# A change to a kernel

A Trainium2 kernel in raw Bass. Each change is traced through the code before it is run; then its result is given, and at the end why.

## The inputs

From the reference program:

~~~python
D_MODEL = 1024
BATCH = 1
SEQ = 2048
DEPTH = 2
CHUNK = 64
D_MIX = D_MODEL
HEAD_DIM = 64
ATT_WIDTH = D_MIX // 2
ATT_HEADS = ATT_WIDTH // HEAD_DIM
ATT_KV_HEADS = ATT_HEADS // 4
ATT_GROUP = ATT_HEADS // ATT_KV_HEADS
KV_WIDTH = ATT_KV_HEADS * HEAD_DIM
WINDOW = 128
WINDOW_CHUNKS = WINDOW // CHUNK
POOL_WIDTH = D_MIX // 4
POOL_WINDOWS = (2, 4, 8, 16)
POOL_GROUPS = len(POOL_WINDOWS)
POOL_GROUP_DIM = POOL_WIDTH // POOL_GROUPS
RET_WIDTH = D_MIX // 4
RET_HEADS = RET_WIDTH // HEAD_DIM
ROPE_BASE = 10000.0
IN_SIZES = (ATT_WIDTH, KV_WIDTH, KV_WIDTH, POOL_WIDTH, RET_WIDTH, RET_WIDTH, RET_WIDTH, RET_WIDTH)
D_IN = sum(IN_SIZES)
IN_SPLITS = [int(s) for s in np.cumsum(IN_SIZES)[:-1]]
N_EXPERTS = 32
N_EXPERT_GROUPS = 8
EXPERTS_PER_GROUP = N_EXPERTS // N_EXPERT_GROUPS
TOP_K = 2
D_EXPERT = D_MODEL // 2
EPS = 1e-6
kernel_name = "hybrid_swa_pool_retention_grouped_moe"
_drawn_inputs = setup_inputs
def setup_inputs(seed: int = 0) -> dict:
    key = jax.random.key(seed)
    ks = jax.random.split(key, 16)
    f32 = jnp.float32
    n = lambda k, shape, sc: jax.random.normal(k, shape, f32) * sc
    return {
        "x": n(ks[0], (BATCH, SEQ, D_MODEL), 1.0),
        "norm_mix": 1.0 + n(ks[1], (DEPTH, D_MODEL), 0.1),
        "w_in": n(ks[2], (DEPTH, D_MODEL, D_IN), D_MODEL ** -0.5),
        "q_norm": 1.0 + n(ks[3], (DEPTH, HEAD_DIM), 0.1),
        "k_norm": 1.0 + n(ks[4], (DEPTH, HEAD_DIM), 0.1),
        "sinks": n(ks[5], (DEPTH, ATT_HEADS), 0.5),
        "pool_w": n(ks[6], (DEPTH, POOL_GROUPS, POOL_GROUP_DIM, POOL_GROUP_DIM), POOL_GROUP_DIM ** -0.5),
        "pool_scale": 1.0 + n(ks[7], (DEPTH, POOL_WIDTH), 0.1),
        "w_out": n(ks[8], (DEPTH, D_MIX, D_MODEL), 0.5 * D_MIX ** -0.5),
        "norm_ffn": 1.0 + n(ks[9], (DEPTH, D_MODEL), 0.1),
        "router_w": n(ks[10], (D_MODEL, N_EXPERTS), D_MODEL ** -0.5),
        "router_b": n(ks[11], (N_EXPERTS,), 0.01),
        "w_gate": n(ks[12], (DEPTH, N_EXPERTS, D_MODEL, D_EXPERT), D_MODEL ** -0.5),
        "w_up": n(ks[13], (DEPTH, N_EXPERTS, D_MODEL, D_EXPERT), D_MODEL ** -0.5),
        "w_down": n(ks[14], (DEPTH, N_EXPERTS, D_EXPERT, D_MODEL), 0.5 * D_EXPERT ** -0.5),
    }
def setup_inputs(seed=0):
    import zlib
    import numpy as np
    out = dict(_drawn_inputs(seed))
    spreads = {}
    factors = {'sinks': 6.636}
    for name, (base, spread) in spreads.items():
        noise = np.random.default_rng([zlib.crc32(name.encode()), seed]).standard_normal(out[name].shape)
        drawn = base * np.exp(spread * noise) if base else spread * noise
        out[name] = __import__('jax').numpy.asarray(drawn.astype(out[name].dtype))
    for name, factor in factors.items():
        out[name] = (out[name] * factor).astype(out[name].dtype)
    return out
~~~

## The kernel

This version passes the check below. Parts that the changes do not touch are left out, as marked.

~~~python
from contextlib import ExitStack
import numpy as np
import concourse.bass as bass
from concourse import mybir
P = 128
SEQ, D, DEPTH = 2048, 1024, 2
TILES = SEQ // P
DC = D // P
DIN = 2048
HD = 64
QW, KVW, UW, RW = 512, 128, 256, 256
Q0, K0, V0 = 0, QW, QW + KVW
U0 = V0 + KVW
RQ0 = U0 + UW
RV0, RG0 = RQ0 + 2 * RW, RQ0 + 3 * RW
NE, DE = 32, 512
# ... lines 17 to 38 left out
FACTORED = range(2, 14)
PRODS = 4 * WHOLE + 7 * len(FACTORED) + 4
ACT_OUTS = 4 * WHOLE + 4 * len(FACTORED) + 4
DVE_OUTS = 3 * len(FACTORED)
SLOTS = 4
FACTORED_BLOCKS = 7 * len(FACTORED)
# ... lines 45 to 108 left out
def small_parameters(norm_mix, norm_ffn, q_norm, k_norm, sinks, pool_w, pool_scale, router_w, router_b):
    both = lambda a: np.concatenate([a, a], 1)[:, :, None]
# ... lines 111 to 117 left out
    router = np.broadcast_to(by_quarters(router_w, 0).reshape(1, P, DC * NE), (DEPTH, P, DC * NE))
    bias = np.broadcast_to(router_b.reshape(1, 1, NE), (DEPTH, P, NE))
    return np.ascontiguousarray(np.concatenate(
        [np.repeat(norm_mix.reshape(DEPTH, 4, PIECE), 32, 1), per_chunk(norm_ffn), both(q_norm), both(k_norm), heads, maps,
         per_chunk(pool_scale), router, bias, by_quarters(norm_ffn, 1).reshape(DEPTH, P, DC)], 2))
def program(nc, x, small, w_in, w_out, w_gate, w_up, w_down, consts_d, rot_d, pads_d, out):
# ... lines 124 to 128 left out
    with ExitStack() as ctx:
# ... lines 130 to 133 left out
        bank = [ctx.enter_context(nc.psum_tensor(f"bank{i}", [P, 512], F32)) for i in range(8)]
        bA, bB, bC, bD, bE, bF, bIP0, bIP1 = bank
# ... lines 136 to 140 left out
        ident, before, ones, causal = (const(n) for n in ("ident", "before", "ones", "causal"))
# ... lines 142 to 187 left out
        ring = [wts[:, 2048 * k:2048 * k + 2048].rearrange("p (d c) -> p d c", d=4) for k in range(SLOTS)]
# ... lines 189 to 209 left out
        raw_uT, uT, sums, sums2 = (part("mix", 2 * (P + n)).rearrange("p (j n) -> p j n", j=2) for n in (0, 16, 16, 16))
# ... lines 211 to 235 left out
        ring_full = [sem(f"ring_full{k}") for k in range(SLOTS)]
        made_ready, made_stored = sem("made_ready"), [sem(f"made_stored{k}") for k in range(3)]
        prod_done, act_out, dve_out = sem("prod_done"), sem("act_out"), sem("dve_out")
# ... lines 239 to 255 left out
        neg_max, exp_done, probs_ready = sem("neg_max"), sem("exp_done"), sem("probs_ready")
        inner_ready, pe_h2T, h2T_ready, pe_router = sem("inner_ready"), sem("pe_h2T"), sem("h2T_ready"), sem("pe_router")
        pe_ykv, kvd_read, ysq_ready, z_ready = sem("pe_ykv"), sem("kvd_read"), sem("ysq_ready"), sem("z_ready")
        exp_gate, silu_ready, yc_ready = sem("exp_gate"), sem("silu_ready"), sem("yc_ready")
        pe_pT, pT_ready, maps_ready, pe_fold, fold_ready = sem("pe_pT"), sem("pT_ready"), sem("maps_ready"), sem("pe_fold"), sem("fold_ready")
        pe_uT, uT_ready, pool_ready = sem("pe_uT"), sem("uT_ready"), sem("pool_ready")
# ... lines 262 to 265 left out
        parts_read, exp_router, picks_ready, pe_rank = sem("parts_read"), sem("exp_router"), sem("picks_ready"), sem("pe_rank")
# ... lines 267 to 277 left out
        def gu_at(f, k, w):
            n = 2 * f + k
            return (bC, bD, bE)[n // 3][:, (n % 3) * w:(n % 3) * w + w]
# ... lines 281 to 294 left out
        def wait_alone(e, s, value):
            e.wait_ge(s, value)
            e.sem_inc(passed, 1)
# ... lines 298 to 304 left out
        def prod_of(l, s, j):
            return l * PRODS + 4 * WHOLE + (s - 2) * 7 + j + 1
# ... lines 307 to 318 left out
        def rows_of(t):
            return proj[0 if t == TILES - 1 else t % 4]
        def columns(t, n):
            return rows_of(t)[:, 512 * n:512 * n + 512]
# ... lines 323 to 328 left out
        def slot_full(l, k):
            return l * (BLOCKS // SLOTS * 16) + (k // SLOTS + 1) * 16
# ... lines 331 to 343 left out
        def _(e):
# ... lines 345 to 347 left out
            with e.Fori(0, DEPTH) as l:
# ... lines 349 to 398 left out
                def load_block(k):
                    j = k % 7
                    if k >= FACTORED_BLOCKS:
                        n, d = (k - FACTORED_BLOCKS) // 2, 4 * ((k - FACTORED_BLOCKS) % 2)
                    else:
                        n, d = 2 * (k // 7 % 2) + (j == 5), 4 * (j in (1, 5))
                    if k < FACTORED_BLOCKS and j in (2, 3, 4, 6):
                        i = k // 7 % 2 * 4 + {4: 0, 3: 1, 2: 2, 6: 3}[j]
                        src = wt[i * P:i * P + P, :]
                    else:
                        src = w_in[bass.ds(l, 1), n, :, d * 512:(d + 4) * 512].rearrange("o p c -> p (o c)")
                    e.dma_start(ring[k % SLOTS].rearrange("p d c -> p (d c)"), src).then_inc(ring_full[k % SLOTS], 16)
# ... lines 411 to 413 left out
                    e.dma_start(out[rows(s - 1), :], xr[1 - b]).then_inc(x_stored, 16)
                    if s < TILES - 1:
                        if s > 1:
                            wait_alone(e, h2T_ready, t0 - 1)
                        wait_alone(e, x_stored, t0 * 16)
                        for a in range(4):
                            e.dma_start(hq[32 * a:32 * a + 32, :].rearrange("p (g c) -> p g c", g=4),
                                        out[rows(s - 1), PIECE * a:PIECE * a + PIECE].rearrange("(g s) c -> s g c", g=4)).then_inc(hq_full, 16)
                def step(s, b, front, back, tail):
                    t0 = l * TILES + s
                    if s == TILES:
                        wait_alone(e, slots_written, (t0 - 2) * 32)
                        wait_alone(e, chosen_ready, l + 1)
                        chosen0 = e.value_load(chosen[0:1, 0:1], min_val=0, max_val=NE - 1)
                        e.dma_start(tab[:, 0, 0, :], table[bass.ds(e.snap(chosen0 * STRIDE), P), :]).then_inc(early_in, 16)
# ... lines 429 to 434 stand in the diff
                            wait_alone(e, rows0_in, h0 + 16)
                        e.dma_start(hrows[rows(s - 2), :], h2n if s <= TILES else hq).then_inc(h_stored, 16)
                    if front:
                        if tail:
                            wait_alone(e, rope_ready, t0 - 1)
                        e.dma_start(rt[b].rearrange("p n h d -> p (n h d)"), rot_d[rows(s), :]).then_inc(rt_full[b], 16)
                        if s == 0:
                            wait_alone(e, hT_ready, t0 + 1)
                            load_pieces(1)
                            load_x(xr[b], xr_full[b], s)
                            load_rest()
                            wait_alone(e, hT_ready, t0 + 2)
                            load_pieces(2)
                            for i in range(4):
                                store_made(i)
                            wait_alone(e, hT_ready, t0 + 3)
                            load_pieces(3)
                            for i in range(4, 8):
                                store_made(i)
                            clear()
                        if tail:
                            wait_alone(e, x_stored, (t0 - 1) * 16)
                            load_x(xr[b], xr_full[b], s)
                    if s == 1:
                        for k, n in enumerate((2, 3, 3)):
                            wait_alone(e, made_stored[k], (l + 1) * n * 16)
                        wait_alone(e, prod_done, whole_prod(l, 2, 1))
                        for k in range(SLOTS):
                            load_block(k)
# ... lines 464 to 470 stand in the diff
                        for n in range(2):
                            wait_alone(e, prod_done, whole_prod(l, TILES - 1, n))
                            for k in range(2):
                                load_block(FACTORED_BLOCKS + SLOTS + 2 * n + k)
                    if s + 4 < TILES:
                        wait_alone(e, hT_ready, t0 + 4)
                        load_pieces(s + 4)
                    if back and s != TILES - 1:
                        store_x(s, b)
                def load_weights(i, b, n=None):
                    for g in range(2):
                        for k, w in enumerate((w_gate, w_up)):
                            src = w[bass.ds(l, 1), bass.ds(i, 1), :, :].rearrange("o u (p d) f -> p (o u d) f", d=DC)
                            e.dma_start(wexp[:, b, g, k * 2048:(k + 1) * 2048].rearrange("p (d f) -> p d f", d=4),
                                        src[:, 4 * g:4 * g + 4, :]).then_inc(w_full[g][b], 16)
# ... lines 486 to 539 left out
        def _(e):
# ... lines 541 to 561 left out
            with e.Fori(0, DEPTH) as l:
                def step(s, b, front, back, tail):
                    t0 = l * TILES + s
                    o = 1 - b
                    if back:
# ... lines 567 to 570 left out
                    if front:
                        wait_columns(lambda on, n: wait_alone(e, on, n), l, s, 2)
                        wait_alone(e, rt_full[b], half_count(l, s, b))
                        src = rows_of(s)[:, RQ0:RQ0 + 512].rearrange("p (h k d) -> p h k d", h=8, k=2)
                        dst = rk.rearrange("p (h k d) -> p h k d", h=8, k=2)
                        cos, sin = rt[b][:, 0], rt[b][:, 1]
                        if back:
# ... lines 578 to 586 left out
                        if back:
                            wait_alone(e, pe_pv, t0)
                        wait_columns(lambda on, n: wait_alone(e, on, n), l, s, 1)
                        e.tensor_copy(v0w[b][0:64, :], rows_of(s)[0:64, V0:V0 + KVW])
                        e.drain()
                        e.tensor_copy(v0w[o][64:128, :], rows_of(s)[64:128, V0:V0 + KVW]).then_inc(vw_ready, 1)
# ... lines 593 to 598 left out
                        wait_alone(e, uT_ready, t0 + 1)
                        e.tensor_copy(uT[:, :, 16:], raw_uT)
# ... lines 601 to 626 left out
                    if tail:
# ... lines 628 to 699 left out
        def _(e):
# ... lines 701 to 706 left out
            with e.Fori(0, DEPTH) as l:
                a(warm[:, :], cst[:, 0:1], ACT.Copy)
# ... lines 709 to 717 left out
                def whole_columns(t, n):
                    e.wait_ge(prod_done, whole_prod(l, t, n))
                    a(columns(t, n), bIP[n % 2][:, :], ACT.Copy).then_inc(act_out, 1)
                def partial_columns(s, i):
                    n = 2 * (s % 2)
                    t, u = pair_of(s)
                    e.wait_ge(prod_done, prod_of(l, s, (0, 2, 4, 5)[i]))
                    a((columns(t, n), columns(u, n), columns(u, n + 1), columns(t, n + 1))[i], bIP0[:, :], ACT.Copy).then_inc(act_out, 1)
                def folded(j):
                    e.wait_ge(pe_fold, l * 2 + j + 1)
                    for k in range(2):
                        a(wout[:, 4 + j, 512 * k:512 * k + 512], (bC, bD, bE, bF)[2 * j + k][:, :], ACT.Copy)
                    e.drain().then_inc(fold_ready, 1)
                def step(s, b, front, back, tail):
# ... lines 732 to 750 left out
                    if back:
                        e.wait_ge(pe_qkrT, t0)
                        for g in range(2):
                            a(qT[:, g].rearrange("p c j n -> p j c n"),
                              bC[:, 256 * g:256 * g + 256].rearrange("p (j c n) -> p j c n", j=2, c=2), ACT.Copy, scale=qgs[:, 0:1])
                        a(kTr[:, :, :, o], bD[:, 0:256].rearrange("p (g c n) -> p g c n", g=2, c=2), ACT.Copy,
                          scale=kg).then_inc(qkT_ready, 1)
                        wait_columns(e.wait_ge, l, s - 1, 3)
                        a(eg, rows_of(s - 1)[:, RG0:RG0 + RW], ACT.Exp, scale=-1.0).then_inc(exp_gate, 1)
                    if s in FACTORED:
# ... lines 761 to 764 left out
                    if back:
                        e.wait_ge(neg_max, t0)
                        for k in range(2):
                            for g in range(4):
                                n = 4 * k + g
                                a(pr[:, k, g], (bC, bD)[k][:, g * P:(g + 1) * P], ACT.Exp, bias=stat[:, 16 + n:17 + n],
                                  scale=1.0, accum_out=stat[:, 24 + n:25 + n])
                        a(stat[:, 40:48], stat[:, 32:40], ACT.Exp).then_inc(exp_done, 1)
# ... lines 773 to 775 left out
                        whole_columns(TILES - 1, 2 * (s - TILES + 2))
                    def router_in():
                        e.wait_ge(pe_parts, t0 - 1)
                        a(logits4, bA[:, 0:P], ACT.Copy).then_inc(parts_read, 1)
                    def router():
                        e.wait_ge(r2_ready, t0 - 1)
                        e.wait_ge(pe_router, t0 - 1)
                        a(es, bA[:, 256:288], ACT.Exp, scale=stat[:, 1:2]).then_inc(exp_router, 1)
                    def sumsq_new(s, o):
                        e.wait_ge(x_new, (l * TILES + s) * 2)
                        a(squares, xr[o], ACT.Square, accum_out=stat[:, 4:5]).then_inc(sumsq_2, 1)
                    def h2T_in():
                        e.wait_ge(pe_h2T, l * 2 + s - TILES + 1)
                        a(h2T[:, 4:8], bB[:, :].rearrange("p (d n) -> p d n", d=4), ACT.Copy).then_inc(h2T_half, 1)
                        if s > TILES:
                            a(h2T[:, 0:4], bA[:, :].rearrange("p (d n) -> p d n", d=4), ACT.Copy)
# ... lines 792 to 804 stand in the diff
                        a(hq, own, ACT.Copy, scale=stat[:, 5:6]).then_inc(h2n_ready, 1)
                    if back:
                        e.wait_ge(pe_ykv, t0)
                        for k in range(2):
                            a(ysq[:, k], (bE, bF)[k][:, 256:384].rearrange("p (h e) -> p h e", h=2), ACT.Square)
                        e.drain().then_inc(ysq_ready, 1)
                    if front:
                        if s > 0:
                            e.wait_ge(pool_ready, t0)
                        e.wait_ge(pe_uT, t0 + 1)
# ... lines 815 to 820 stand in the diff
                        partial_columns(s, 3)
                    if back:
                        e.wait_ge(pe_pT, t0)
                        for k in range(2):
                            a(prT[:, k].rearrange("p g n -> p (g n)"), (bC, bD)[k][:, :], ACT.Copy)
                        e.drain().then_inc(pT_ready, 1)
                        if s + 3 < TILES:
                            sumsq_front(s + 3)
                        if s == TILES:
                            sumsq_new(TILES - 1, b)
                            h2T_in()
                    if s in (TILES - 2, TILES - 1):
                        whole_columns(TILES - 1, 2 * (s - TILES + 2) + 1)
                    if back:
                        e.wait_ge(pe_pv, t0)
                        a(mixT[:, 0:4].rearrange("p j n -> p (j n)"), bF[:, :], ACT.Copy).then_inc(attn_ready, 1)
                        e.wait_ge(pe_ycT, t0)
                        a(mixT[:, 6:8].rearrange("p j n -> p (j n)"), bE[:, 0:256], ACT.Copy).then_inc(ycT_ready, 1)
                        if s == 1:
                            whole_columns(2, 3)
                        if s == TILES:
                            router_in()
                            router()
                            e.wait_ge(h2n_ready, t0 - 1)
                            a(by_column[0].rearrange("p (d a i) -> p a d i", a=4, d=DC), h2n.rearrange("p (a d i) -> p a d i", a=4, d=DC),
                              ACT.Copy).then_inc(columns_ready, 1)
# ... lines 847 to 849 left out
                def rows0_in_columns(turn):
                    e.wait_ge(pe_rows0, turn + 1)
                    for d in range(4):
                        a(xT_at(0, P)[:, d], bC[:, d * P:(d + 1) * P], ACT.Copy, scale=gffn8[:, d:d + 1])
# ... lines 854 to 858 left out
                with e.Fori(0, R) as r:
# ... lines 860 to 863 left out
                    def y_scale(i, b):
                        if BY_ROWS[i]:
# ... lines 866 to 870 left out
                            for k in range(2):
# ... lines 872 to 875 left out
                                a(ysb[b][:, 512 * k:512 * k + 512], (bF, bIP0)[k][:, :], ACT.Copy,
# ... lines 877 to 880 left out
                        for g in range(GROUPS[i]):
                            y = ysb[b][:, g * PIECE:(g + 1) * PIECE]
                            a(y, y, ACT.Copy, scale=tab[:, i, g, 1:2].bitcast(F32)).then_inc(y_scaled, 1)
                    def expert(i, half, b, w):
# ... lines 885 to 889 left out
                        a(sgm[:, 0:2], bC[:, 0:3 * w].rearrange("p (k n) -> p k n", n=w)[:, 0::2], ACT.Silu).then_inc(silu_done, 1)
# ... lines 891 to 898 left out
        def _(e):
# ... lines 900 to 922 left out
                        v.scalar_tensor_tensor(out=t, in0=y, scalar=y, in1=half, op0=ALU.mult, op1=ALU.mult)
                    else:
                        v.tensor_tensor(t, y, y, ALU.mult)
                        e.drain()
                        v.scalar_tensor_tensor(out=t, in0=t, scalar=-0.5, in1=val, op0=ALU.mult, op1=ALU.mult)
                    e.drain()
                    v.scalar_tensor_tensor(out=dst if k == 2 else y, in0=t, scalar=1.5, in1=y, op0=ALU.add, op1=ALU.mult)
                    e.drain()
            def bc(ap, shape):
                return ap.to_broadcast(shape)
            e.wait_ge(consts_full, 16)
            with e.Fori(0, DEPTH) as l:
                e.wait_ge(par_full, (l + 1) * 16)
                v.tensor_tensor(rw, rw, bc(gffn8.unsqueeze(2), [P, DC, NE]), ALU.mult)
                v.tensor_tensor(pw, pw, bc(pscale.unsqueeze(2), [P, 2, P]), ALU.mult).then_inc(maps_ready, 1)
                v.tensor_scalar(qgs[:, :], qg, HD ** -0.5, None, ALU.mult)
# ... lines 939 to 951 stand in the diff
                    else:
                        pieces = xq.rearrange("p (g d n) -> p g d n", g=4, d=DC)
# ... lines 954 to 959 stand in the diff
                    b11, b21, b12, b22 = of[:, 0, 0:2048], of[:, 0, 2048:4096], of[:, 1, 0:2048], of[:, 1, 2048:4096]
                    if i == 0:
                        for q in range(4):
                            e.wait_ge(win0_full[q], (l + 1) * 16)
                        e.wait_ge(win_full[1], (l + 1) * 16)
                    if i == 4:
                        for n in (2, 3):
                            e.wait_ge(win_full[n], (l + 1) * 16)
                    k, before_it = ((0, None), (1, None), (2, None), (1, l * 48 + 16),
                                    (0, l * 32 + 16), (2, l * 48 + 16), (1, l * 48 + 32), (2, l * 48 + 32))[i]
                    if before_it is not None:
                        e.wait_ge(made_stored[k], before_it)
                    one, two = ((b12, b11), (b22, b12), (b22, made[0]), (b21, made[2]),
                                (b12, b11), (b22, b12), (b22, made[0]), (b21, made[1]))[i]
                    v.tensor_tensor(made[k], one, two, ALU.subtract)
                    e.drain().then_inc(made_ready, 1)
                def finish_columns(s, i):
# ... lines 977 to 980 left out
                    e.wait_ge(prod_done, prod_of(l, s, (1, 3, 6)[i]))
                    v.tensor_tensor(to, to, bIP1[:, :], ALU.add).then_inc(dve_out, 1)
                def qk_sums(s):
                    wait_columns(e.wait_ge, l, s, 0)
                    wait_columns(e.wait_ge, l, s, 1)
                    v.tensor_tensor(sq, rows_of(s)[:, 0:640], rows_of(s)[:, 0:640], ALU.mult)
# ... lines 987 to 990 left out
                def qk_scaled(s):
                    v.tensor_tensor(qn.rearrange("p (h d) -> p h d", h=8), rows_of(s)[:, 0:512].rearrange("p (h d) -> p h d", h=8),
                                    bc(stat[:, 52:60].unsqueeze(2), [P, 8, HD]), ALU.mult)
                    for k in range(2):
                        v.tensor_tensor(kn.rearrange("p (g k d) -> p g k d", g=2, k=2)[:, :, k],
                                        rows_of(s)[:, 512:640].rearrange("p (h d) -> p h d", h=2),
# ... lines 997 to 1010 left out
                def add_blocks(s):
                    ahead = (s + 1) // 2 % 2
                    e.wait_ge(prod_done, whole_prod(l, 2, 3) if s == 1 else prod_of(l, s, 5))
# ... lines 1014 to 1027 left out
                def step(s, b, front, back, tail):
                    t0 = l * TILES + s
                    o = 1 - b
                    def h2T_in():
# ... lines 1032 to 1034 left out
                        else:
                            e.wait_ge(pe_h2T, l * 2 + s - TILES + 1)
                            v.tensor_copy(h2T[:, 0:4], bA[:, :].rearrange("p (d n) -> p d n", d=4))
                        e.drain().then_inc(h2T_ready, 1)
                    if s == 0:
                        hT_of(0)
                        hT_of(1)
# ... lines 1042 to 1045 left out
                        hT_of(2)
                        for i in range(4, 8):
                            make(i)
                        hT_of(3)
# ... lines 1050 to 1052 left out
                    if back:
                        e.wait_ge(pe_qkrT, t0)
                        v.tensor_copy(rT.rearrange("p j n -> p (j n)"), bE[:, :]).then_inc(rT_ready, 1)
                    if s == TILES:
                        add_x(TILES - 1, b, 0)
                        place(l, TILES - 1, o, bA)
                    if front and back:
                        qk_sums(s)
                    if s in FACTORED:
                        finish_columns(s, 0)
                    if back:
# ... lines 1064 to 1069 left out
                        if isinstance(s, int) and s == 1:
                            for k in range(2):
                                v.memset((bC, bD)[k][:, :].rearrange("p (g c n) -> p g c n", g=2, c=2)[:, :, 0, 64:128], -3e38)
                            e.drain()
                        for k in range(2):
                            v.tensor_reduce(stat[:, 8 + 4 * k:12 + 4 * k], (bC, bD)[k][:, :].rearrange("p (g n) -> p g n", g=4),
# ... lines 1076 to 1082 left out
                    if tail and s != TILES:
                        if back:
# ... lines 1085 to 1091 left out
                    if back:
# ... lines 1093 to 1097 left out
                        v.tensor_tensor(sg, eg, rows_of(s - 1)[:, RG0:RG0 + RW], ALU.mult).then_inc(silu_ready, 1)
                        e.wait_ge(exp_done, t0)
# ... lines 1100 to 1105 left out
                    if front and back:
                        qk_scaled(s)
                    if back:
# ... lines 1109 to 1112 left out
                    if s in FACTORED:
                        finish_columns(s, 1)
                    if back:
                        e.wait_ge(ysq_ready, t0)
                        v.tensor_reduce(stat[:, 48:52], ysq.rearrange("p a j e -> p (a j) e"), X, ALU.add)
                        e.drain()
                        rstd(stat[:, 48:52], stat[:, 48:52], HD)
                        for k in range(2):
                            v.tensor_tensor(z[:, k], (bE, bF)[k][:, 256:384].rearrange("p (h e) -> p h e", h=2),
                                            bc(stat[:, 48 + 2 * k:50 + 2 * k].unsqueeze(2), [P, 2, HD]), ALU.mult)
                        e.drain().then_inc(z_ready, 1)
                    if s == TILES:
                        h2T_in()
                        norm_2(TILES - 1, b)
                    if tail and s < TILES:
                        route(l, s, b)
                    elif s > TILES:
                        pick_experts(l, s)
                    if s == TILES:
                        pick_experts(l, s)
# ... lines 1133 to 1142 stand in the diff
                        add_x(s, o, 1)
                        if s % 2 and s < 12:
                            add_blocks(s)
                        norm_2(s, o)
                    elif s == TILES:
                        add_x(s, o, 0)
                        add_x(s, o, 1)
                        weigh_experts()
                        place(l, s, b)
                    elif tail and not back:
                        place(l, s, b)
                def first_of(vals, width, top, hot, rev):
                    v.tensor_reduce(top, vals, X, ALU.max)
                    e.drain()
                    v.scalar_tensor_tensor(out=r32[:, 0:width], in0=vals, scalar=top, in1=rev, op0=ALU.is_equal, op1=ALU.mult)
                    e.drain()
# ... lines 1159 to 1210 left out
                def place(l, s, b, bank=bE):
                    t0 = l * TILES + s
                    def pay_in():
                        e.wait_ge(slots_free, t0 - 1)
                        v.tensor_scalar(pay[b][:, :].bitcast(F32).rearrange("p (k c) -> p k c", k=2)[:, :, 1], stat[:, 6:8],
                                        stat[:, 3:4], None, ALU.mult)
                        v.tensor_copy(pay[b][:, :].rearrange("p (k c) -> p k c", k=2)[:, :, 0], tok[:, :])
                        e.drain()
                    if s <= TILES:
                        pay_in()
                    e.wait_ge(pe_rank, t0 - 1)
                    v.tensor_tensor(slots, bank[:, 384:416], base[:, :], ALU.add)
                    e.drain()
                    if s == TILES + 1:
                        spot(1)
                    v.tensor_tensor(base[:, :], bank[:, 416:448], base[:, :], ALU.add)
                    v.tensor_tensor_reduce(junk, oh1, slots, 1.0, 0.0, ALU.mult, ALU.add, slotf[:, 0:1])
                    e.drain()
                    v.tensor_tensor_reduce(junk, oh2, slots, 1.0, 0.0, ALU.mult, ALU.add, slotf[:, 1:2])
                    e.drain().then_inc(rank_read, 1)
                    if s > TILES:
                        weigh_experts()
                        pay_in()
                    v.tensor_copy(sloti[b][:, :], slotf).then_inc(slots_ready, 1)
                    v.tensor_scalar(tok[:, :], tok[:, :], float(4 * P), None, ALU.add)
# ... lines 1236 to 1347 left out
        def _(e):
# ... lines 1349 to 1353 left out
            def tr(dst, src, m=P):
                return nc.tensor.transpose(dst, src, ident[0:m, 0:m])
# ... lines 1356 to 1359 left out
            with e.Fori(0, DEPTH) as l:
# ... lines 1361 to 1366 left out
                def step(s, b, front, back, tail):
# ... lines 1368 to 1370 left out
                    def whole(t, n, part=(0, DC)):
# ... lines 1372 to 1382 left out
                        for d in range(*part):
# ... lines 1384 to 1389 left out
                            else:
                                k = FACTORED_BLOCKS + 2 * n + d // 4
                                if d % 4 == 0:
                                    e.wait_ge(ring_full[k % SLOTS], slot_full(l, k))
                                weights = ring[k % SLOTS][:, d % 4]
                            i = mm(bIP[n % 2][:, :], hT[:, d], weights, start=(d == 0), stop=(d == DC - 1))
                        if part[1] == DC:
                            i.then_inc(prod_done, 1)
                    def factor(j):
# ... lines 1399 to 1417 left out
                        e.wait_ge(ring_full[k % SLOTS], slot_full(l, k))
                        top, low = by_d(blocks_12[pair % 2]), by_d(blocks_22[pair % 2])
                        own = (top[:, 0:4], top[:, 4:8], sums_of[1], sums_of[2], sums_of[0], sums_of[3], low)[j]
                        for d in range(4):
                            i = mm(bIP[j in (1, 3, 6)][:, :], own[:, d], ring[k % SLOTS][:, d], start=(d == 0 and j in (0, 1, 3)),
                                   stop=(d == 3), skip_group_check=True)
                        i.then_inc(prod_done, 1)
                    def fill(u):
                        if s == 1:
                            whole(2, u // 2, (u % 2 * 4, u % 2 * 4 + 4))
                        if s in FACTORED and u < 7:
                            factor(u)
                        if s in (TILES - 2, TILES - 1) and u in (0, 2, 3, 6):
                            m = (0, 2, 3, 6).index(u)
                            whole(TILES - 1, 2 * (s - TILES + 2) + m // 2, (m % 2 * 4, m % 2 * 4 + 4))
                    def sumsq(t):
                        e.wait_ge(sumsq_f, l * TILES + t + 1)
                        if t > 0:
                            e.wait_ge(hT_ready, l * TILES + t)
                        if back:
                            e.wait_ge(kvd_read, t0)
                        for a in range(4):
                            i = mm(bB[32 * a:32 * a + 32, 256:260], const("fold"), xss, start=True, stop=True)
                        i.then_inc(pe_sumsq, 1)
                    def u_turn():
                        wait_columns(e.wait_ge, l, s, 1)
                        if s > 0:
                            e.wait_ge(uT_ready, t0)
                        if tail:
                            e.wait_ge(parts_read, t0 - 1)
                        for k in range(2):
                            i = tr(bA[:, 128 + 256 * k:256 + 256 * k], rows_of(s)[:, U0 + P * k:U0 + P * k + P])
                        i.then_inc(pe_uT, 1)
                    def y_at(a, j):
                        return (bE, bF)[a][:, 256 + 64 * j:320 + 64 * j]
                    def rank(t0, bank=bE):
                        e.wait_ge(picks_ready, t0 - 1)
                        mm(bank[:, 384:416], before, pick, start=True, stop=True)
                        mm(bank[:, 416:448], ones, pick, start=True, stop=True).then_inc(pe_rank, 1)
                    def h2T_turn(o):
                        for d in range(DC):
                            dst = (bA, bB)[d // 4][:, (d % 4) * P:(d % 4) * P + P]
                            for a in range(4):
                                at = a * PIECE + d * 32
                                i = mm(dst[32 * a:32 * a + 32], xr[o][:, at:at + 32], ident, start=True, stop=True)
                        i.then_inc(pe_h2T, 1)
                    def project(t1, o, k, part):
                        for n in range(*part):
                            d = (4, 5, 0, 1, 2, 3, 6, 7)[n]
                            if n == 0:
                                e.wait_ge(wout_full, (l + 1) * 16)
                                wait_alone(e, pool_ready, t1)
                            if n == 2:
                                e.wait_ge(attn_ready, t1)
                            if n == 6:
                                e.wait_ge(ycT_ready, t1)
                            i = mm(bIP[k][:, :], dT[o][:, d - 4] if d in (4, 5) else mixT[:, d],
                                   wout[:, d, 512 * k:512 * k + 512], start=(n == 0), stop=(n == DC - 1))
                        if part[1] == DC:
                            i.then_inc(pe_oproj, 1)
                    def router_parts():
                        e.wait_ge(h2T_ready, t0 - 1)
                        if s < TILES:
                            e.wait_ge(uT_ready, t0)
                        if s >= TILES:
                            e.wait_ge(h2T_half, l * 2 + s - TILES + 1)
                        for d in range(DC):
                            i = mm(bA[32 * (d % 4):32 * (d % 4) + 32, 0:P], rw[:, d], h2T[:, d], start=(d < 4), stop=(d >= 4))
                        i.then_inc(pe_parts, 1)
                    def router_fold():
                        e.wait_ge(parts_read, t0 - 1)
                        mm(bA[:, 256:288], logits4, const("fold"), start=True, stop=True).then_inc(pe_router, 1)
                    if s == TILES:
                        e.wait_ge(act_out, whole_out(l, TILES - 1, 2))
                        project(t0 - 1, b, 0, (0, DC))
                        e.wait_ge(kvd_read, t0 - 1)
                        rank(t0 - 1, bA)
                        e.wait_ge(act_out, whole_out(l, TILES - 1, 3))
                    if back:
                        if first:
                            e.wait_ge(fold_ready, l * 2 + 2)
                        if not first:
                            e.wait_ge(pT_ready, t0 - 1)
                            e.wait_ge(ycT_ready, t0 - 1)
                        if tail:
                            e.wait_ge(rank_read, t0 - 2 if s == TILES else t0 - 1)
                        e.wait_ge(qk_ready, t0)
                        for j in range(4):
                            tr(bC[:, j * P:(j + 1) * P], qn[:, j * P:(j + 1) * P])
                        for g in range(2):
                            tr(bD[:, g * P:(g + 1) * P], kn[:, g * P:(g + 1) * P])
                        e.wait_ge(rope_ready, t0)
                        for j in range(4):
                            i = tr(bE[:, j * P:(j + 1) * P], rk[:, j * P:(j + 1) * P])
                        i.then_inc(pe_qkrT, 1)
                    def fold(j):
                        e.wait_ge(wout_full, (l + 1) * 16)
                        e.wait_ge(maps_ready, l + 1)
                        for k in range(2):
                            i = mm((bC, bD, bE, bF)[2 * j + k][:, :], pw[:, j], wout[:, 4 + j, 512 * k:512 * k + 512], start=True, stop=True)
                        i.then_inc(pe_fold, 1)
                    if s == 0:
# ... lines 1520 to 1532 left out
                        u_turn()
                        whole(1, 3)
                        sumsq(3)
                    fill(0)
                    fill(1)
                    if s == TILES:
                        project(t0 - 1, b, 1, (0, 4))
                    if back:
                        e.wait_ge(qkT_ready, t0)
                        for g in range(2):
                            for c in range(2):
                                for a in range(2):
# ... lines 1545 to 1547 left out
                                    dst = (bC, bD)[a]
# ... lines 1549 to 1557 left out
                        e.wait_ge(rT_ready, t0)
                        for j in range(2):
                            for a in range(2):
                                ph = slice(64 * a, 64 * a + 64)
                                mm((bE, bF)[a][:, j * P:(j + 1) * P], rT[ph, 2 + j], rT[ph, j], start=True, stop=True)
                        for j in range(2):
                            for a in range(2):
                                ph = slice(64 * a, 64 * a + 64)
                                i = mm(y_at(a, j), rT[ph, j], state[o][ph, j], start=False, stop=False, skip_group_check=True)
                        i.then_inc(pe_scores, 1)
                    if s == TILES:
                        project(t0 - 1, b, 1, (4, DC))
                    if tail and not back:
                        e.wait_ge(x_new, (t0 - 1) * 2)
                        e.wait_ge(kvd_read, t0 - 1)
                        h2T_turn(b)
# ... lines 1574 to 1586 stand in the diff
                            ph = slice(64 * (h % 2), 64 * (h % 2) + 64)
                            mm(bB[ph, 64 * (h // 2):64 * (h // 2) + 64], rk[:, 256 + 64 * h:320 + 64 * h],
                               rv[:, 64 * h:64 * h + 64], start=True, stop=True)
                        e.wait_ge(inner_ready, t0)
                        for a in range(2):
                            for j in range(2):
# ... lines 1593 to 1598 stand in the diff
                            project(t0, o, k, (0, 2))
                        e.wait_ge(rank_read, t0 - 1)
                        e.wait_ge(kvd_read, t0)
                        h2T_turn(b)
                    fill(5)
                    if back:
                        e.wait_ge(probs_ready, t0)
                        for a in range(2):
                            for g in range(4):
                                i = tr((bC, bD)[a][:, g * P:(g + 1) * P], pr[:, a, g])
                        i.then_inc(pe_pT, 1)
                    fill(6)
                    if back:
                        e.wait_ge(pT_ready, t0)
                        e.wait_ge(vw_ready, t0)
                        e.wait_ge(z_ready, t0)
                        for g in range(2):
                            for c in range(2):
                                for a in range(2):
                                    ph = slice(64 * a, 64 * a + 64)
                                    val = (v0w[o] if c == 0 else rows_of(s - 1)[:, V0:V0 + KVW])[:, 64 * g:64 * g + 64]
                                    dst = bF[ph, :].rearrange("p (j n) -> p j n", j=4)[:, 2 * g:2 * g + 2, 64 * c:64 * c + 64]
                                    i = mm(dst, val, prT[:, a, 2 * g + c], start=True, stop=True)
                        i.then_inc(pe_pv, 1)
                        e.wait_ge(yc_ready, t0)
                        for j in range(2):
                            i = tr(bE[:, j * P:(j + 1) * P], yc[:, j * P:(j + 1) * P])
                        i.then_inc(pe_ycT, 1)
                    fill(7)
                    if back and s + 3 < TILES:
                        sumsq(s + 3)
                    if back and s < TILES - 1:
                        for k in range(2):
                            if s == 1:
                                e.wait_ge(act_out, whole_out(l, 2, 2 + k))
                            elif s in FACTORED:
# ... lines 1635 to 1638 left out
                            if k == 0 and tail:
                                rank(t0)
                    elif s == TILES:
# ... lines 1642 to 1644 left out
                        router_fold()
                        project(t0, o, 1, (2, DC))
                        rank(t0)
                    elif tail:
                        if not back:
# ... lines 1650 to 1657 left out
                def rows_turn(turn):
                    wait_alone(e, rows0_in, turn * 16 + 16)
                    for d in range(DC):
                        dst = (bC, bIP1)[d // 4][:, d % 4 * P:d % 4 * P + P]
# ... lines 1662 to 1666 left out
                def add_spots(k):
                    e.wait_ge(columns_ready, l * 2 + k + 1)
                    e.wait_ge(spots_ready, l * 2 + k + 1)
                    for d in range(DC):
                        j = mm((bC, bIP1)[d // 4][:, d % 4 * P:d % 4 * P + P], by_column[k][:, d * P:d * P + P], spots[k], start=False, stop=True, skip_group_check=True)
# ... lines 1672 to 1677 left out
                def turn_of(h, turn):
# ... lines 1679 to 1724 left out
                turn_of(e.snap(halves), e.snap(turns))(0, 0, 0, WIDTHS[0])
                R = read_rounds(e, l)
                with e.Fori(0, R) as r:
                    h, turn = e.snap(halves), e.snap(turns)
                    expert = turn_of(h, turn)
# ... lines 1730 to 1745 left out
    arrays.update((name, by_quarters(inputs[name], 2)) for name in ("w_gate", "w_up"))
# ... lines 1747 to 1755 left out
~~~

## The check

Each version is built for the chip and then run in the instruction-level simulator with its race detector on. The run must end, and the outputs must be finite and agree with the reference within bounds. A version can fail by a data race, a semaphore race, a deadlock, NaN or inf, wrong values, a read of memory that it has not written, or a refusal by the build. The simulator fills memory that was never written with NaN and refuses most reads of bytes that still belong to an earlier tile.

## Change 1, to the kernel above

~~~diff
--- before.py
+++ after.py
@@ -429,6 +429,9 @@
                         wait_alone(e, prod_done, (l + 1) * PRODS)
                         load_weights(chosen0, 0)
                         store_x(TILES - 1, 1 - b)
+                    if s in FACTORED:
+                        wait_alone(e, prod_done, prod_of(l, s, 0))
+                        load_block((s - 2) * 7 + SLOTS)
                     if tail:
                         wait_alone(e, h2n_ready, t0 - 1)
                         if s == TILES:
@@ -464,7 +467,7 @@
                         wait_alone(e, prod_done, whole_prod(l, 2, 3))
                         load_x(xr[b], xr_full[b], s)
                     if s in FACTORED:
-                        for j in range(7):
+                        for j in range(1, 7):
                             wait_alone(e, prod_done, prod_of(l, s, j))
                             load_block((s - 2) * 7 + j + SLOTS)
                     if s == TILES - 2:
@@ -792,13 +795,12 @@
                             e.drain().then_inc(h2T_ready, 1)
                     if tail and not back:
                         h2T_in()
-                    if tail and s != TILES:
-                        router_in()
                     if s in FACTORED:
                         partial_columns(s, 2)
                     if tail and s != TILES:
+                        router_in()
+                    if tail and not back:
                         router()
-                    if tail and not back:
                         own = xr[1 - TILES % 2]
                         a(by_column[1].rearrange("p (d a i) -> p a d i", a=4, d=DC), own.rearrange("p (a d i) -> p a d i", a=4, d=DC),
                           ACT.Copy, scale=stat[:, 5:6]).then_inc(columns_ready, 1)
@@ -815,6 +817,8 @@
                         for k in range(2):
                             i = a(raw_uT[:, k], bA[:, 128 + 256 * k:256 + 256 * k], ACT.Copy)
                         i.then_inc(uT_ready, 1)
+                    if tail and back and s != TILES:
+                        router()
                     if s == 1:
                         whole_columns(2, 2)
                     if s in FACTORED:
@@ -939,13 +943,14 @@
                 v.tensor_copy(base[:, :], const("slot0"))
                 v.memset(state[0], 0.0)
                 e.drain()
-                def hT_of(t):
+                def norm_of(t):
                     e.wait_ge(pe_sumsq, l * TILES + t + 1)
                     rstd(rfq, bB[:, 256:260], D)
                     for g in range(4):
                         piece_of = xq[:, PIECE * g:PIECE * g + PIECE]
                         v.scalar_tensor_tensor(out=piece_of, in0=piece_of, scalar=rfq[:, g:g + 1], in1=gmix, op0=ALU.mult, op1=ALU.mult)
                     e.drain()
+                def turn_of(t):
                     if t < WHOLE or t % 2:
                         to = whole_hT(t) if t < WHOLE else blocks_12[(t - 1) // 2 % 2]
                         v.transpose(to.rearrange("p (d g n) -> p g d n", d=DC, g=4), xq)
@@ -954,6 +959,9 @@
                         for k, to in enumerate((block_21, blocks_22[(t - 1) // 2 % 2])):
                             v.transpose(to.rearrange("p (d g n) -> p g d n", d=4, g=4), pieces[:, :, 4 * k:4 * k + 4])
                     e.drain().then_inc(hT_ready, 1)
+                def hT_of(t):
+                    norm_of(t)
+                    turn_of(t)
                 e.wait_ge(x_adds, e.snap(halves) * 2 + 1)
                 def make(i):
                     of = win[:, 2 * (i // 4):2 * (i // 4) + 2].rearrange("p n d c -> p n (d c)")
@@ -1133,10 +1141,12 @@
                     if s in FACTORED:
                         finish_columns(s, 2)
                     if s > 0 and s + 3 < TILES:
-                        hT_of(s + 3)
+                        norm_of(s + 3)
+                    if back and tail and s < TILES - 1:
+                        place(l, s, b)
+                    if s > 0 and s + 3 < TILES:
+                        turn_of(s + 3)
                     if back and s < TILES - 1:
-                        if tail:
-                            place(l, s, b)
                         add_x(s, o, 0)
                         if s == TILES - 2:
                             choose()
@@ -1574,13 +1584,9 @@
                         mm(bF[:, 0:P], ones, causal, start=True, stop=True).then_inc(pe_numbers, 1)
                     fill(2)
                     fill(3)
+                    fill(4)
                     if tail and s != TILES:
                         router_parts()
-                    fill(4)
-                    if front and back:
-                        u_turn()
-                    if tail and s != TILES:
-                        router_fold()
                     if back:
                         rv = rows_of(s - 1)[:, RV0:RV0 + RW]
                         for h in range(4):
@@ -1593,6 +1599,10 @@
                                 hh = 2 * j + a
                                 i = mm(y_at(a, j), iT[:, hh], rv[:, 64 * hh:64 * hh + 64], start=False, stop=True, skip_group_check=True)
                         i.then_inc(pe_ykv, 1)
+                    if front and back:
+                        u_turn()
+                    if tail and s != TILES:
+                        router_fold()
                     if s == TILES:
                         for k in range(2):
                             e.wait_ge(x_new, (t0 - 2) * 2 + k + 1)
~~~

### Trace

1. Hunks in order.
- Sync queue: `load_block((s - 2) * 7 + SLOTS)` for j=0 moves ahead of the `h2n_ready` wait; the later loop becomes `range(1, 7)`. It touches `ring[k % SLOTS]` and `ring_full`.
- ACT: `router_in()` (reads bA[:, 0:128], increments `parts_read`) moves behind `partial_columns(s, 2)`. `router()` (reads bA[:, 256:288]) stays in place only for `tail and not back`; for `tail and back and s != TILES` it moves behind the `raw_uT` copies from bA.
- DVE: `hT_of` splits into `norm_of` (reads bB[:, 256:260], writes `xq`) and `turn_of` (increments `hT_ready`); `place` (reads bE[:, 384:448]) goes between them.
- PE: `fill(4)` precedes `router_parts()`; `u_turn()` and `router_fold()` move behind the `pe_ykv` matmuls. The bank is bA; the semaphores are `pe_parts`, `pe_uT` and `pe_router`.

2. Sync hunk. For s=2, j=0 waits for `prod_of(l, 2, 0)` and loads block 4 into ring 0, whose previous block 0 was consumed by that product. At s=7 the block is 39, ring 3, previous block 35 = (7-2)*7+0. At s=13 it is 81, previous 77. The order j=0..6 is kept, and each block is still issued once per step. The product at j=0 comes from `fill(0)`, which on PE precedes anything in this step that the later DMAs feed. This closes.

3. Does the moved `router_in` form a cycle with PE? ACT at s in FACTORED first waits for `prod_of(l, s, 4)`, produced by `fill(4)`. PE issues `fill(4)` before `router_parts()`, so the product does not need `parts_read`. ACT then waits for `pe_parts`, which comes next on PE. At s=14 and 15 there is no `partial_columns`, and `fill(4)` is empty because only units 0, 2, 3 and 6 do work. No cycle here.

4. Does the later `u_turn` form one? After `router_in`, ACT waits for `pe_ykv` (t0), and PE produces that before `u_turn`. PE needs `inner_ready` for it; its DVE producer is in omitted lines, but printed DVE code places `route` after the `ysq_ready` work. ACT next waits for `pool_ready` (t0) and `pe_uT` (t0+1), copies, increments `uT_ready`, then waits for `pe_router`. PE issues `u_turn` and `router_fold` with `parts_read` already given. The waits can all be met as far as the lines show.

5. `router_parts` writes bA[:, 0:128]. For s < TILES it waits for `uT_ready` t0, the previous step's copies. The previous step's `router` read now comes after `uT_ready`, so is it covered? On PE `rank(t0)` of the previous step waits for `picks_ready`, which depends on the routing that used `exp_router` (route's lines are omitted). ACT must also have passed its previous `router` before its later `e.drain().then_inc(pT_ready, 1)`, and PE waited for `pT_ready` in the previous step before `pe_pv`. That closes the cross-step side.

6. Now bA within one step, s=5, tail, front and back true. PE runs:
`i = tr(bA[:, 128 + 256 * k:256 + 256 * k], ...)` for k=0, 1, then `i.then_inc(pe_uT, 1)`, then `router_fold`: `e.wait_ge(parts_read, t0 - 1)` and `mm(bA[:, 256:288], logits4, const("fold"), ...)`.
`u_turn` already held the same `parts_read` value, so the second wait adds nothing. The matmul can run directly after the last transpose.

7. ACT in the same step: `e.wait_ge(pe_uT, t0 + 1)`, then `a(raw_uT[:, k], bA[:, 128 + 256 * k:256 + 256 * k], ACT.Copy)`. These reads cover columns 128:256 and 384:512, all four quadrants. The fold matmul writes columns 256:288 on the same partitions. The bytes are disjoint, but the bank is one: bA, 512 fp32 columns.

8. Is there an order between the fold matmul and those copies? The matmul's completion is `pe_router`; in the new ACT order that wait is in `router()`, after the copies. The copies' completion is `uT_ready`; `router_fold` does not wait for it, and `router_parts` waits only for the older value t0. Neither direction is ordered. Before the change ACT ran `router()` with its `pe_router` wait before the copies, and this ordered fold before copy. The move removed precisely that order.

9. Do disjoint columns excuse it? The Trainium skill's PSUM page states that a TensorE write and a ScalarE read of one bank and quadrant at once collide even at disjoint columns, and should be guarded by bank and quadrant. The kernel guards bA this way elsewhere: `u_turn` waits for `parts_read`, although it writes 128: and the reader uses 0:128. ACT may come late because of the `ysq` work, but that is timing and orders nothing.

10. First trip with it: the first step having front, back and tail, in the first layer. Later ones up to s=15 repeat it; for s=TILES front is false, and `router()` there is untouched.

11. DVE hunk. At s=5 `norm_of(8)` writes `xq` and drains; `place` uses `slots`, `junk`, `pay` and `base`; `turn_of(8)` reads `xq`. No printed `place` line touches `xq`. `place` waits for `pe_rank` t0-1, which PE gives in the `k == 0 and tail` branch. Before it PE runs `sumsq(s + 3)`, which needs `hT_ready` l*16+8, given by the previous step's `turn_of(7)`. So delaying `turn_of(8)` blocks nothing. At s=13 and 14 only `place` remains. `place` on s=15 is not reached, as before. The new closure `turn_of` is in DVE's scope; PE's function of that name is defined in its own block.

12. bB: the later kv matmuls write bB[:, 0:128] after waits in omitted lines. `norm_of` keeps its read position, so its order is not worsened.

13. Ranking: the unordered bA pair in steps 6 to 8 is structural and present in every steady step; no deadlock, shape or space fault appeared. The forecast is a PSUM bank race between `router_fold` on PE and the `raw_uT` copies on ACT. The doubt is whether the detector compares whole banks when the actual timings may miss each other.

Verdict before the run: it fails with a data race (chance of passing: 22 in 100).

### Result

The version failed with a data race.

~~~text
PsumBankConflict: PSUM bank conflict (core 0): Activation READ(bank0) and the earlier PE WRITE(bank0) both use PSUM bank 0, partitions 0-31, and nothing orders them: the earlier instruction is PE instruction #299 and engine Activation is only synchronized with PE instructions through #298.
Prior Instruction I-14273 :  PE Matmult wait:S[parts_read]>=R[PE_tmp_13843] out=[dt.float32@bank0_set+256:[[512, 128], [1, 32]]] in=[dt.float32@cst_set+548:[[822, 128], [1, 32]], dt.float32@arena_set+22248:[[25792, 128], [1, 128]]] start_tensor_calc=True stop_tensor_calc=True tile_size=(128, 128) tile_position=(0, 0)  update:S[pe_router]++1
Current Instruction I-6611 : ACT Activation wait:S[pe_uT]>=R[Activation_tmp_6443] out=[dt.float32@arena_set+21128:[[25792, 128], [1, 128]]] in=[dt.float32@bank0_set+128:[[512, 128], [1, 128]], 0, 1, 0] func=ActivationFunctionType.Copy 
~~~

## Trying a fix

Steps 6 to 8 found this fault. The earlier PE write at `bank0_set+256`, 32 columns wide and raising `pe_router`, is `router_fold`; the ACT read at `bank0_set+128`, waiting for `pe_uT`, is the k=0 `raw_uT` copy. PE #299 is the fold, #298 the last known. The fold needs `uT_ready` at t0 + 1.

~~~diff
--- before.py
+++ after.py
@@ -1497,4 +1497,6 @@
                     def router_fold():
                         e.wait_ge(parts_read, t0 - 1)
+                        if front:
+                            e.wait_ge(uT_ready, t0 + 1)
                         mm(bA[:, 256:288], logits4, const("fold"), start=True, stop=True).then_inc(pe_router, 1)
                     if s == TILES:
~~~

The fold now starts after both `raw_uT` copies, and `router()` still waits for `pe_router`, so bA has one user at a time. ACT makes the copies before that wait, and `pe_ykv` and `pe_uT` are already issued, so no cycle shows. At s >= TILES `front` is false, so no unreachable count is awaited. The remaining risk is a second fault hidden in left-out lines, such as what orders `pool_ready` or the split DVE work. Chance of passing: 84 in 100.

The patched version passed the check.

The run confirms that the added wait removes the reported conflict and brings no deadlock; the patched version was not run on a chip. This cures the fault: the bank is kept to one engine by a real order. Given up is the overlap of the fold matmul with the `raw_uT` copies. PE work queued behind the fold, such as `fill(5)`, also waits for them. No hunk of the change was tested alone.

## Why change 1 failed

The Trainium skill's PSUM page gives the deciding rule: guard by bank and quadrant, because disjoint columns do not separate two engines. Before the change, the `pe_router` wait in ACT's earlier `router()` ordered the fold before the copies. That page records error 1004 and mostly wrong reader data for overlapping accesses. A chip is therefore exposed whenever the two overlap; not run.

The trace in hindsight. Steps 6 to 8 decided it, and they hold. The result settles step 13's doubt: the checker compares by bank and partitions, not by bytes, and reports the pair because nothing orders it. Step 4 rested on left-out lines for `inner_ready`. Step 12 did not need left-out lines: before the kv matmuls PE runs the printed `e.wait_ge(rT_ready, t0)`, and DVE raises that count after the previous step's `norm_of` has read bB. The failing run stopped at the race, so it did not test these orders over the whole kernel. The patched version keeps those orders and passed.

To carry over. When a wait is moved later on the consuming engine, list every access it ordered by PSUM bank and quadrant, including reads of other columns of that bank that now come before it.
